# A change to a kernel

A Trainium2 kernel in raw Bass. Each change is traced through the code before it is run; then its result is given, and at the end why.

## The inputs

From the reference program:

~~~python
D_MODEL = 1024
BATCH = 1
SEQ = 512
DEPTH = 1
DEC_BATCH = 8
DEC_SEQ = 1
PAST_LEN = 1024
PAGE_SIZE = 128
N_GROUPS = 3
GROUP_WINDOWS = (128, 512, 2048)
GROUP_DILATIONS = (1, 4, 16)
HEADS_PER_GROUP = 8
HEAD_DIM = 64
ATTN_WIDTH = HEADS_PER_GROUP * HEAD_DIM
QKV_WIDTH = N_GROUPS * ATTN_WIDTH
CONV_CH = D_MODEL
CONV_WIDTH = 31
D_FF = 4 * D_MODEL
BLOCK = 128
IN_WIDTH = 3 * QKV_WIDTH + 2 * CONV_CH + 2 * D_MODEL
EPS = 1e-6
ATTN_SCALE = 1.0 / math.sqrt(HEAD_DIM)
kernel_name = "dilated_swa_conformer_conv_gated_hybrid_step"
_drawn_inputs = setup_inputs
def setup_inputs(seed: int = 0) -> dict:
    key = jax.random.key(seed)
    ks = jax.random.split(key, 24)
    f32 = jnp.float32
    nrm = lambda k, shape, scale: jax.random.normal(k, shape, f32) * scale
    inp = {}
    inp['x_prompt'] = nrm(ks[0], (BATCH, SEQ, D_MODEL), 1.0)
    inp['x_sample'] = nrm(ks[1], (DEC_BATCH, DEC_SEQ, D_MODEL), 1.0)
    for g in range(N_GROUPS):
        lb = min(GROUP_WINDOWS[g], PAST_LEN)
        shape = (DEPTH, DEC_BATCH, lb, HEADS_PER_GROUP, HEAD_DIM)
        inp['cache_k%d' % (g + 1)] = nrm(ks[2 + 2 * g], shape, 1.0)
        inp['cache_v%d' % (g + 1)] = nrm(ks[3 + 2 * g], shape, 1.0)
    inp['state_conv'] = nrm(ks[8], (DEPTH, DEC_BATCH, CONV_WIDTH - 1, CONV_CH), 0.5)
    inp['norm1_g'] = 1.0 + nrm(ks[9], (DEPTH, D_MODEL), 0.05)
    inp['w_in'] = nrm(ks[10], (DEPTH, D_MODEL, IN_WIDTH), D_MODEL ** -0.5)
    inp['q_norm_g'] = 1.0 + nrm(ks[11], (DEPTH, N_GROUPS, HEAD_DIM), 0.05)
    inp['k_norm_g'] = 1.0 + nrm(ks[12], (DEPTH, N_GROUPS, HEAD_DIM), 0.05)
    inp['conv_w'] = nrm(ks[13], (DEPTH, CONV_WIDTH, CONV_CH), CONV_WIDTH ** -0.5)
    inp['conv_b'] = nrm(ks[14], (DEPTH, CONV_CH), 0.01)
    inp['conv_ln_g'] = 1.0 + nrm(ks[15], (DEPTH, CONV_CH), 0.05)
    inp['conv_ln_b'] = nrm(ks[16], (DEPTH, CONV_CH), 0.01)
    inp['w_attn_out'] = nrm(ks[17], (DEPTH, ATTN_WIDTH, D_MODEL), ATTN_WIDTH ** -0.5)
    inp['w_conv_out'] = nrm(ks[18], (DEPTH, CONV_CH, D_MODEL), CONV_CH ** -0.5)
    inp['w_o'] = nrm(ks[19], (DEPTH, D_MODEL, D_MODEL), D_MODEL ** -0.5)
    inp['norm2_g'] = 1.0 + nrm(ks[20], (DEPTH, D_MODEL), 0.05)
    inp['w_ff1'] = nrm(ks[21], (DEPTH, D_MODEL, D_FF), D_MODEL ** -0.5)
    inp['w_ff2'] = nrm(ks[22], (DEPTH, D_FF, D_MODEL), D_FF ** -0.5)
    return inp
def setup_inputs(seed=0):
    import zlib
    import numpy as np
    out = dict(_drawn_inputs(seed))
    spreads = {}
    factors = {'q_norm_g': 8.0, 'conv_b': 8.0, 'conv_ln_g': 2.84, 'conv_ln_b': 8.0}
    for name, (base, spread) in spreads.items():
        noise = np.random.default_rng([zlib.crc32(name.encode()), seed]).standard_normal(out[name].shape)
        drawn = base * np.exp(spread * noise) if base else spread * noise
        out[name] = __import__('jax').numpy.asarray(drawn.astype(out[name].dtype))
    for name, factor in factors.items():
        out[name] = (out[name] * factor).astype(out[name].dtype)
    return out
~~~

## The kernel

This version passes the check below. Parts that the changes do not touch are left out, as marked.

~~~python
from contextlib import ExitStack
import concourse.bass as bass
from concourse import mybir
F32 = mybir.dt.float32
F32R = mybir.dt.float32r
I32 = mybir.dt.int32
ALU = mybir.AluOpType
ACT = mybir.ActivationFunctionType
AX = mybir.AxisListType
P = 128
D = 1024
KT = D // P
TP = 512
NB = TP // P
TS = 8
T = TP + TS
HT = T // 2
G = 3
HEADS = 8
E = 64
AW = HEADS * E
CW = 31
EPS = 1e-6
BIG = 1e30
HIGHEST = 3e38
RES = 4
RJ = TP // RES
DIL = (1, 4, 16)
CACHE = (128, 512, 1024)
SROWS = (128, 128, 67)
SKEYS = sum(SROWS)
COL_Q, COL_K, COL_V = 0, G * AW, 2 * G * AW
COL_GA = 3 * G * AW
COL_GB = COL_GA + D
COL_GATE_A = COL_GB + D
COL_GATE_C = COL_GATE_A + D
U_GLU = 0
U_QKV = U_GLU + 16
PER_T = 9 + 2
U_CGATE = U_QKV + 4 * PER_T
U_COUT = U_CGATE + 8
U_AOUT = U_COUT + 8
U_WO = U_AOUT + 4
U_FF = U_WO + 8
GLU_TAPS = 8
SQ_TREE = ((0, 1, 2, 0), (2, 3, 4, 0), (0, 2, 0, 2), (4, 5, 6, 0), (6, 7, 8, 0), (4, 6, 0, 5), (0, 4, 0, 6))
GATE_PARTS = ((2, 2), (2, 1), (2, 1), (1, 1))
TB_PER_T = 28
TAP_SLOTS = (1, 0, 0, 3, 3, 3, 4, 4, 7, 3, 4, 4, 4, 6)
def conv_schedule():
    taps = [(tile, tap) for tap in range(GLU_TAPS, CW) for tile in range(2)]
    cuts, at = [], 0
    for n in TAP_SLOTS:
        cuts.append(taps[at:at + n])
        at += n
    assert at >= len(taps)
    return cuts
def build_step(nc, x_prompt, x_sample, cache_k1, cache_v1, cache_k2, cache_v2, cache_k3, cache_v3,
# ... lines 59 to 65 left out
    def rows(a):
        return a[0].rearrange("b r h e -> b r (h e)")
    ctx = ExitStack()
    with ctx:
        def sem(name):
            return ctx.enter_context(nc.semaphore(name))
        BASE = 16512
        def place(name, shape, dt, at):
            size = 4
            for n in shape[1:]:
                size *= n
            at = (at + 31) // 32 * 32
            return nc.alloc_sbuf_tensor_at(name, shape, dt, offset=BASE + at), at + size
# ... lines 79 to 88 left out
        ident, pos = place("ident", [P, P], F32, pos)
# ... lines 90 to 98 left out
        NCV = CW + 4
# ... lines 100 to 103 left out
        s_small, pos = place("s_small", [P, 16], F32, pos)
# ... lines 105 to 109 left out
        UW = CW - 1 + T
# ... lines 111 to 114 left out
        QR = pos
# ... lines 116 to 123 left out
        state_sum, at = place("state_sum", [P, E], F32, at)
# ... lines 125 to 129 left out
        TQ = TP + G * TS
# ... lines 131 to 143 left out
        GEND = QR + 4 * 17656
# ... lines 145 to 153 left out
        SAMPLE_END = at
# ... lines 155 to 157 left out
        KB = at
# ... lines 159 to 166 left out
        GA = at
        gate_a, at = place("gate_a", [P, KT, T], F32, at)
        s_prob, at = place("s_prob", [TS * HEADS, SKEYS], F32, at)
# ... lines 170 to 172 left out
        SMALL = at
# ... lines 174 to 210 left out
        ps = ctx.enter_context(nc.psum_tensor("ps", [P, 8, 512], F32))
        SC_COL = 300
        def x_psum(i):
            if i < NB:
                return ps[:, 2 * i:2 * i + 2, :].rearrange("p h (k c) -> p (h k) c", k=4)
            return ps[:, 4, 0:KT * TS].rearrange("p (k c) -> p k c", k=KT)
        def pair(n):
            return ps[:, 2 * n:2 * n + 2, 0:HT]
        def halves(a):
            return a.rearrange("p (h c) -> p h c", h=2)
        gate_rows = nc.dram_tensor("gate_rows", [P, KT, T], F32).ap()
        scratch = nc.dram_tensor("new_qkv", [3, G * TS, AW], F32).ap()
        stat_store = nc.dram_tensor("stat_store", [4 * HEADS, 4, P], F32).ap()
        row_in = mask[0:32, :].rearrange("p (a c) -> p a c", a=4)
        def by_residue(a):
            return a.rearrange("p (r j) -> p j r", r=RES)
# ... lines 227 to 233 left out
        chan_in = sem("chan_in")
# ... lines 235 to 251 left out
        glu_sig_done = sem("glu_sig_done")
        u_done = sem("u_done")
        tap_done = sem("tap_done")
        sconv = sem("sconv")
# ... lines 256 to 315 left out
        s_exp = sem("s_exp")
        s_rs = sem("s_rs")
        s_pn = sem("s_pn")
# ... lines 319 to 362 left out
            def load(a, b, it, src, dst=None):
                sp.wait_ge(split_done, at_(a + 1, b, it))
                sp.dma_start(w_raw[a % 2][:, :, :] if dst is None else dst, src).then_inc(raw_full[a % 2], 16)
            def copy_rows(g, which, b, part=0, parts=1):
                src = rows((cache_k, cache_v)[which][g])
                dst = rows((sk, sv)[which][g])
                n = CACHE[g] - 1 if g < 2 else CACHE[g]
                skip = CACHE[g] - n
                r0, r1 = part * n // parts, (part + 1) * n // parts
                sp.dma_start(dst[bass.ds(b, 1), r0:r1, :], src[bass.ds(b, 1), skip + r0:skip + r1, :]).then_inc(copies, 16)
# ... lines 373 to 433 left out
        def qkv_pair(pe, unit, tt, t2):
            def cnt(per_t, n):
                return at_(per_t * t2 + n, 2 * per_t, tt)
            tb = [0]
            def bank():
                n = tb[0]
                tb[0] += 1
                pe.wait_ge(tb_free, cnt(TB_PER_T, n + 1))
                return 6 + n % 2
            def project(i):
                if i == 0:
                    if t2 or tt:
                        pe.wait_ge(exp_done, cnt(16, 0))
                elif i == 1:
                    pe.wait_ge(o_norm, cnt(2, 2))
                elif i == 2:
                    pe.wait_ge(gate_copied, cnt(2, 2))
                else:
                    pe.wait_ge(norm_done, cnt(6, i - 2))
                unit(U_QKV + PER_T * t2 + i, 2 * PER_T, tt, pair(i % 3), x_high, x_low).then_inc(unit_done, 1)
            gate_at = [0]
            def gate_parts(count):
                for _ in range(count):
                    f, k = gate_at[0] // KT, gate_at[0] % KT
                    gate_at[0] += 1
                    if k == 0:
                        pe.wait_ge(gate_copied, cnt(2, f + 2))
                    mm = unit(U_QKV + PER_T * t2 + 9 + f, 2 * PER_T, tt, pair(2), x_high, x_low, part=k)
                    if k == KT - 1:
                        mm.then_inc(unit_done, 1)
            def sums(i):
                pe.wait_ge(sq_split, cnt(6, i + 1))
                for h in range(2):
                    nb = bank()
                    for part in (sq_high, sq_low):
                        mm = pe.matmul(ps[:, nb, 0:HT], head_ones_r[:, :], part[:, i % 2, h * HT:(h + 1) * HT],
                                       start=part is sq_high, stop=part is sq_low)
                mm.then_inc(tb_full, 2)
            def kv_transposes(src):
                nb = bank()
                for blk in range(NB):
                    mm = pe.transpose(ps[:, nb, blk * P:(blk + 1) * P], src[:, blk * P:(blk + 1) * P], ident[:, :])
                mm.then_inc(tb_full, 1)
            def new_transposes():
                nb = bank()
                for n, rows_of in enumerate((qk[:, 0, TP:TQ], qk[:, G, TP:TQ], v_feat[:, 0, TP:TQ])):
                    mm = pe.transpose(ps[0:G * TS, nb, n * P:(n + 1) * P], rows_of, ident[:, :])
                mm.then_inc(tb_full, 1)
# ... lines 482 to 495 left out
            def turn(s):
                for hh in range(2):
                    pe.wait_ge(exp_done, cnt(16, 4 * s + 2 * hh + 2))
                    nb = bank()
                    for n in range(0 if s else 1, 4):
                        mm = pe.transpose(ps[:, nb, n * P:(n + 1) * P], probs[:, hh, n * P:(n + 1) * P], ident[:, :])
                    mm.then_inc(tb_full, 1)
            def attend(s):
                pe.wait_ge(tb_free, cnt(TB_PER_T, tb[0] + 2))
                here = slice(s * P, (s + 1) * P)
                for n, kb, g, nb, first, last in ((0, s - 1, 0, 2, True, False), (1, s, 0, 2, s == 0, True),
                                                  (2, s, 1, 3, True, False), (3, s, 2, 3, False, True)):
                    if kb < 0:
                        continue
                    for hh in range(2):
                        hp = slice(hh * E, (hh + 1) * E)
                        mm = pe.matmul(ps[hp, nb, here], v_tok[:, kb, g, hp], probs_t[:, hh, n * P:(n + 1) * P], start=first, stop=last)
                return mm
            for i in range(8):
                if i == 2:
                    pe.wait_ge(u_done, 8 + 2)
                project(i)
                if 1 <= i <= 6:
# ... lines 519 to 537 left out
            for s in range(NB):
# ... lines 539 to 543 left out
                if s + 1 == NB:
                    mm.then_inc(o_done, 1)
                    nb = bank()
                    pe.transpose(ps[0:32, nb, 0:P], stat[:, :], ident[:, :]).then_inc(tb_full, 1)
                gate_parts(GATE_PARTS[s][1])
            assert tb[0] == TB_PER_T and gate_at[0] == 2 * KT
        @block.tensor
        def _(pe):
            def unit(a, b, it, out, high, low, ready=None, k0=0, first=True, last=True, cols=None, part=None, hs=(0, 1)):
                if not part:
                    pe.wait_ge(split_done, at_(a + 1 + 2, b, it))
                wh, wl = w_high[a % 2], w_low[a % 2]
                nk = KT
                if cols is not None:
                    nk = 4
                    wh = wh[:, :, :].rearrange("p k n -> p (k n)").rearrange("p (k n) -> p k n", k=4)
                    wl = wl[:, :, :].rearrange("p k n -> p (k n)").rearrange("p (k n) -> p k n", k=4)
                for k in (range(nk) if part is None else (part,)):
                    if ready is not None:
                        ready(k)
                    n0 = 0 if cols is None else cols
                    for n, (w, x) in enumerate(((wh, high), (wh, low), (wl, high))):
                        for h in hs:
                            mm = pe.matmul(out[:, h, :], w[:, k, n0:n0 + P], x[:, k0 + k, h * HT:(h + 1) * HT],
                                           start=(first and k == 0 and n == 0), stop=(last and k == nk - 1 and n == 2))
                return mm
            pe.wait_ge(consts, 1)
            def x_transposes(i):
                n = P if i < NB else TS
                pe.wait_ge(x_scaled, i + 1)
                if i == NB:
                    pe.wait_ge(x_low_done, 3)
                for k in range(KT):
                    out = ps[:, 2 * i + k // 4, (k % 4) * P:(k % 4) * P + n] if i < NB else ps[:, 4, k * TS:(k + 1) * TS]
                    mm = pe.transpose(out, xn_tok[0:n, i % 2, k * P:(k + 1) * P], ident[0:n, 0:n])
                mm.then_inc(x_tr, 1)
            def warm(count):
                for n in range(count):
                    pe.transpose(ps[:, 7, 0:P], ident[:, :], ident[:, :])
# ... lines 583 to 586 left out
            warm(8)
            x_transposes(2)
            warm(18)
            pe.wait_ge(x_low_done, 3)
            unit(U_GLU, 0, 0, pair(0), x_high, x_low, hs=(0,))
            x_transposes(3)
            x_transposes(4)
            unit(U_GLU + 1, 0, 0, pair(1), x_high, x_low, hs=(0,))
            pe.wait_ge(x_low_done, 5)
            unit(U_GLU, 0, 0, pair(0), x_high, x_low, hs=(1,)).then_inc(unit_done, 1)
            pe.wait_ge(chan_in, 16 * 5)
            for k in range(KT):
                mm = pe.transpose(ps[:, 5, k * NCV:(k + 1) * NCV], chan_rows[:, k * P:(k + 1) * P], ident[0:NCV, 0:NCV])
            mm.then_inc(chan_tr, 1)
            unit(U_GLU + 1, 0, 0, pair(1), x_high, x_low, hs=(1,)).then_inc(unit_done, 1)
            pe.wait_ge(chan_done, 1)
            unit(U_GLU + 2, 0, 0, pair(2), x_high, x_low).then_inc(unit_done, 1)
            unit(U_GLU + 3, 0, 0, pair(3), x_high, x_low).then_inc(unit_done, 1)
            with pe.Fori(1, 3) as it:
                for j in range(4):
                    pe.wait_ge(u_done, at_(j // 2 + 1, 2, it))
                    unit(U_GLU + j, 4, it, pair(j), x_high, x_low).then_inc(unit_done, 1)
            for j in range(4):
                pe.wait_ge(u_done, j // 2 + 1 + 2 * 3)
                if j == 2:
                    pe.wait_ge(sconv, 2)
                    by_parity = ident[:, :].rearrange("p (n o) -> p n o", o=2)
                    for o in range(2):
                        mm = pe.matmul(ps[o * E:(o + 1) * E, 7, SC_COL:SC_COL + KT * TS], state_sum[:, :], by_parity[:, :, o], start=True, stop=True)
                    mm.then_inc(sconv, 1)
                unit(U_GLU + 12 + j, 0, 0, pair(j), x_high, x_low).then_inc(unit_done, 1)
            pe.wait_ge(u_done, 7 + 2)
            pe.wait_ge(head_ones_done, 1)
            for tt in range(2):
                for t2 in range(2):
                    qkv_pair(pe, unit, tt, t2)
            def tile(n, b, it):
                pe.wait_ge(tile_free, at_(n + 1, b, it))
                return pair(n % 2)
            pe.wait_ge(exp_done, 4 * 16)
            for j in range(8):
                if j == 1:
                    pe.wait_ge(o_norm, 2 + 8)
                unit(U_CGATE + j, 0, 0, tile(j, 0, 0), x_high, x_low).then_inc(unit_done, 1)
                if j == 0:
                    pe.wait_ge(gate_copied, 2 + 8)
                    pe.wait_ge(c_summed, 1 + KT)
                    for h in range(2):
                        for odd in range(2):
                            mm = pe.matmul(ps[:, 4 + h, 0:HT], ones[:, :], c_sum[:, odd, h * HT:(h + 1) * HT], start=odd == 0, stop=odd == 1)
                    mm.then_inc(mean_done, 1)
                if j == 1:
                    pe.wait_ge(tb_free, 2 + 4 * TB_PER_T)
                    for k in range(KT):
                        mm = pe.transpose(ps[0:CW - 1 + TS, 6 + k // 4, (k % 4) * P:(k % 4 + 1) * P],
                                          u_in[:, k, TP:UW], ident[:, :])
# ... lines 643 to 658 left out
                if j == 6:
                    pe.wait_ge(s_pn, 1)
                    at = 0
                    for g in range(G):
# ... lines 663 to 666 left out
            for j in range(8):
                unit(U_COUT + j, 0, 0, tile(8 + j, 0, 0), c_high, c_low,
                     ready=(lambda k: pe.wait_ge(c_low_done, k + 1)) if j == 0 else None).then_inc(unit_done, 1)
                if j == 1:
                    pe.wait_ge(s_ptc, 2)
# ... lines 672 to 698 left out
            for j in range(4):
                for c in range(2):
# ... lines 701 to 705 left out
                    mm = unit(U_AOUT + j, 0, 0, pair(n % 3), o_high, o_low, cols=c * P,
                              ready=(lambda k: pe.wait_ge(o_low_done, 1)) if n == 0 else None)
                    mm.then_inc(unit_done if c else half_done, 1)
                if j == 0:
# ... lines 710 to 721 left out
            with pe.Fori(0, 2) as it:
                for j in range(4):
                    unit(U_WO + j, 4, it, tile(24 + j, 4, it), c_high, c_low,
                         ready=(lambda k: pe.wait_ge(m_low, k + 1)) if j == 0 else None).then_inc(unit_done, 1)
            for c in range(2):
                base = U_FF + 32 * c
                tiles = 32 + 24 * c
                if c == 0:
                    for j in range(4):
                        unit(base + j, 0, 0, tile(tiles + j, 0, 0), x_high, x_low,
                             ready=(lambda k: pe.wait_ge(hn_low, k + 1)) if j == 0 else None).then_inc(unit_done, 1)
                        if j == 0:
                            pe.wait_ge(hss_sum, KT + 2)
# ... lines 735 to 741 left out
                def ff2(it):
                    for j in range(4):
                        n = j // 2
                        if j % 2 == 0:
                            out = tile(tiles + 16 + n, 2, it)
                        mm = unit(base + 16 + j, 4, it, out, hid_high, hid_low, k0=8 * (j % 2), first=(j % 2 == 0), last=(j % 2 == 1),
                                  ready=(lambda k: pe.wait_ge(hid_lo, 16 * c + 8 * (j % 2) + k + 1)) if n == 0 else None)
                        mm.then_inc(unit_done, 1)
                def y_transposes(n, b, it):
                    pe.wait_ge(tile_free, at_(tiles + 16 + n + 1 + 2, b, it))
                    pe.wait_ge(y_copied, at_(n + 1, b, it))
                    for blk in range(NB):
                        pe.transpose(ps[:, 4 + n % 2, blk * P:(blk + 1) * P], y_feat[:, n % 2, blk * P:(blk + 1) * P], ident[:, :])
                    pe.transpose(ps[0:TS, 6 + n % 2, 0:P], y_feat[:, n % 2, TP:T], ident[:, :]).then_inc(y_tr, 1)
                if c == 0:
                    with pe.Fori(0, 4) as it:
                        ff2(it)
                else:
                    def ff2_last(b, it, with_prev):
                        for j in range(4):
                            n = j // 2
                            if j % 2 == 0:
                                out = tile(tiles + 16 + n, b, it)
                            mm = unit(base + 16 + j, 2 * b, it, out, hid_high, hid_low, k0=8 * (j % 2), first=(j % 2 == 0), last=(j % 2 == 1),
                                      ready=(lambda k: pe.wait_ge(hid_lo, 16 * c + 8 * (j % 2) + k + 1)) if n == 0 else None)
                            mm.then_inc(unit_done, 1)
                            if j == 2:
                                y_transposes(0, b, it)
                            if j == 0 and with_prev:
                                y_transposes(-1, b, it)
# ... lines 772 to 775 left out
        def ln_silu(act, k):
            act.wait_ge(ln_scaled, k + 1)
            act.activation(conv[:, k, :], conv[:, k, :], ACT.Silu, scale=chan[:, k, C_LNG:C_LNG + 1],
                           bias=chan[:, k, C_LNB:C_LNB + 1]).then_inc(silu_done, 1)
            act.wait_ge(silu_done, k + 1)
            act.activation(c_high[:, k, :], conv[:, k, :], ACT.Copy).then_inc(c_high_done, 1)
        def act_pair(act, cast, done, tt, t2):
            def cnt(per_t, n):
                return at_(per_t * t2 + n, 2 * per_t, tt)
            def next_cast(i):
                cast(U_QKV + PER_T * t2 + i + 2, 2 * PER_T, tt)
            tb = [0]
            def copy_bank(dst, np_, ncols, view=None):
                n = tb[0]
                tb[0] += 1
                act.wait_ge(tb_full, cnt(TB_PER_T, n + 1))
                src = ps[0:np_, 6 + n % 2, 0:ncols]
                if view:
                    src = src.rearrange("p (b c) -> p b c", c=P)
                return act.activation(dst, src, ACT.Copy)
            def root(i):
                tb[0] += 2
                act.wait_ge(tb_full, cnt(TB_PER_T, tb[0]))
                act.activation(halves(rstd[:, i % 2, :]), ps[:, 6:8, 0:HT], ACT.Ln, scale=1.0 / E, bias=eps_col[:, :]).then_inc(tb_free, 2)
                act.wait_ge(tb_free, cnt(TB_PER_T, tb[0] + 2))
                act.activation(rstd[:, i % 2, :], rstd[:, i % 2, :], ACT.Exp, scale=-0.5).then_inc(rs_done, 1)
            for i in range(9):
                if i == 8:
                    act.wait_ge(rows_free, cnt(1, 1))
                    copy_bank(k_tok[:, :, 0, :], P, 512, True).then_inc(tb_free, 1)
                    copy_bank(k_tok[:, :, 1, :], P, 512, True).then_inc(tb_free, 1)
                if i < 8:
                    next_cast(i)
# ... lines 809 to 827 left out
            def exponent(s, parts=range(4)):
                for n in parts:
                    hh, y = n // 2, n % 2
                    c0, c1 = (2 * P, 4 * P) if y else (0 if s else P, 2 * P)
                    col = y * 8 + hh * 4 + s
                    if y == 0:
                        act.wait_ge(max_done, cnt(16, 4 * s + 2 * hh + 2))
                    act.activation(probs[:, hh, c0:c1], ps[:, hh, c0:c1], ACT.Exp, scale=-1.0, bias=stat[:, col:col + 1],
                                   accum_out=stat[:, 16 + col:17 + col]).then_inc(exp_done, 1)
            def gate_copy(f):
                next_cast(9 + f)
                act.activation(halves(gate_stage[:, f, :]), pair(2), ACT.Copy).then_inc(gate_copied, 1)
# ... lines 840 to 864 left out
            def cast(a, b, it):
                act.wait_ge(raw_full[a % 2], at_(16 * (a // 2 + 1), 8 * b, it))
                act.wait_ge(unit_done, at_(a + 1, b, it))
                act.activation(w_high[a % 2][:, :, :], w_raw[a % 2][:, :, :], ACT.Copy).then_inc(cast_done, 1)
            def done(a, b, it):
                act.wait_ge(unit_done, at_(a + 1 + 2, b, it))
# ... lines 871 to 873 left out
            def x_square(i):
                n = P if i < NB else TS
                act.wait_ge(x_in[i], 16)
                if i:
                    act.wait_ge(x_sq, i)
                act.activation(junk[0:n, :], x_tok[0:n, i, :], ACT.Square, accum_out=x_ss[0:n, i:i + 1]).then_inc(x_sq, 1)
                act.wait_ge(x_var, i + 1)
                act.activation(x_rstd[:, i:i + 1], x_rstd[:, i:i + 1], ACT.Sqrt).then_inc(x_sd, 1)
            def x_round(i):
                n = P if i < NB else TS
                act.wait_ge(x_tr, i + 1)
                act.activation(x_high[:, :, i * P:i * P + n], x_psum(i), ACT.Copy).then_inc(x_high_done, 1)
# ... lines 886 to 912 left out
            def ln_square(k):
                act.wait_ge(centred, k + 1)
                act.activation(ln_sq[:, k, :], conv[:, k, :], ACT.Square).then_inc(csq_done, 1)
# ... lines 916 to 1007 left out
                    def y_copy(n):
                        act.wait_ge(y_tr, n + 1)
                        if n >= 2:
                            act.wait_ge(y_out[n % 2], 32 * (n // 2))
                        act.activation(y_tok[:, n % 2, :, :].rearrange("p b c -> p (b c)"), ps[:, 4 + n % 2, :], ACT.Copy).then_inc(y_half, 1)
                        act.activation(ys_tok[:, n % 2, :], ps[0:TS, 6 + n % 2, 0:P], ACT.Copy).then_inc(y_copied, 1)
# ... lines 1014 to 1019 left out
        def x_part(dve, i):
            n = P if i < NB else TS
            dve.wait_ge(x_high_done, i + 1)
            dve.tensor_tensor(x_low[:, :, i * P:i * P + n], x_psum(i),
                              x_high[:, :, i * P:i * P + n].bitcast(F32), ALU.subtract).then_inc(x_low_done, 1)
        def tap(dve, n, k, before):
            dst = conv[:, bass.ds(n, 1), 0:TP].rearrange("p o c -> p (o c)")
            src = u_in[:, bass.ds(n, 1), k:k + TP].rearrange("p o c -> p (o c)")
            w = chan[:, bass.ds(n, 1), k:k + 1].rearrange("p o c -> p (o c)")
            if k == 0:
                dve.tensor_scalar(dst, src, w, chan[:, bass.ds(n, 1), C_BIAS:C_BIAS + 1].rearrange("p o c -> p (o c)"),
                                  ALU.mult, ALU.add).then_inc(tap_done, 1)
            else:
                dve.wait_ge(tap_done, before)
                dve.scalar_tensor_tensor(dst, src, w, dst, ALU.mult, ALU.add).then_inc(tap_done, 1)
        def c_part(dve, k):
            dve.wait_ge(c_high_done, k + 1)
            dve.tensor_tensor(c_low[:, k, :], conv[:, k, :], c_high[:, k, :].bitcast(F32), ALU.subtract).then_inc(c_low_done, 1)
        def dve_pair(dve, split, tt, t2, glu_taps):
            def cnt(per_t, n):
                return at_(per_t * t2 + n, 2 * per_t, tt)
            t = 2 * tt + t2
            def dots(t, step):
# ... lines 1043 to 1048 left out
                if step != 1:
                    dve.wait_ge(k2_in if step else k01_in, 32 * (t + 1))
                    dve.wait_ge(q2_in if step else q01_in, 32 * (t + 1))
                    dve.tensor_tensor(keys, keys, queries, ALU.mult).then_inc(kq_done, 1)
                if step:
                    dve.wait_ge(kq_done, 2 * t + step)
# ... lines 1055 to 1059 left out
            def taps(slot):
                for tile, k in cuts[slot]:
                    n = tt * 4 + 2 * t2 + tile
                    before = at_(8 * GLU_TAPS + per_t * t2 + made[0] - 1, 2 * per_t, tt)
                    tap(dve, n, k, before)
                    made[0] += 1
            def norm(i):
                dve.wait_ge(rs_done, cnt(6, i + 1))
                gain = qk_gain[:, i:i + 1]
                if i % G == 0:
                    dve.scalar_tensor_tensor(halves(qk[:, i, 0:T]), pair(i % 3), gain, halves(rstd[:, i % 2, :]),
                                             ALU.mult, ALU.mult).then_inc(norm_done, 1)
                else:
                    n, to, rs = 2 * (i % 3), by_residue(qk[:, i, 0:TP]), rstd[:, i % 2, :]
# ... lines 1074 to 1077 left out
                    dve.scalar_tensor_tensor(qk[:, i - i % G, TP + i % G * TS:TP + (i % G + 1) * TS], ps[:, n + 1, TP - HT:HT], gain, rs[:, TP:T],
                                             ALU.mult, ALU.mult).then_inc(norm_done, 1)
            for i in range(8):
                split(U_QKV + PER_T * t2 + i + 2, 2 * PER_T, tt)
# ... lines 1082 to 1095 left out
            def maximum(s):
                dve.wait_ge(scores, cnt(4, s + 1))
                dve.memset(s_small[:, 2:3], 0.0)
                for n in range(4):
                    hh, y = n // 2, n % 2
                    c0, c1 = (2 * P, 4 * P) if y else (0 if s else P, 2 * P)
                    col = y * 8 + hh * 4 + s
                    dve.tensor_tensor_reduce(ps[:, hh, c0:c1], ps[:, hh, c0:c1], mask[:, c0:c1], 1.0,
                                             HIGHEST, ALU.add, ALU.min, stat[:, col:col + 1]).then_inc(max_done, 1)
# ... lines 1105 to 1118 left out
        def _(dve):
            def split(a, b, it):
                dve.wait_ge(cast_done, at_(a + 1, b, it))
                dve.tensor_tensor(w_low[a % 2][:, :, :], w_raw[a % 2][:, :, :], w_high[a % 2][:, :, :].bitcast(F32),
                                  ALU.subtract).then_inc(split_done, 1)
            def done(a, b, it):
                dve.wait_ge(unit_done, at_(a + 1 + 2, b, it))
            for i, (s, n) in enumerate(((split_done, 2), (unit_done, 2), (tile_free, 2), (tb_free, 2),
                                        (o_norm, 2), (u_done, 2), (y_copied, 2), (rows_free, 1))):
                dve.memset(credit[:, i:i + 1], 0.0).then_inc(s, n)
            dve.memset(s_small[:, 3:4], 0.0).then_inc(gate_copied, 2)
            dve.memset(s_small[:, 0:1], 0.0).then_inc(hid_done, 2)
            dve.memset(s_small[:, 1:2], 0.0).then_inc(hss_sum, 2)
            dve.memset(x_ss[:, :], 1.0).then_inc(dve_c, 1)
            dve.wait_ge(dve_c, 1)
            def x_variance(i):
                dve.wait_ge(x_sq, i + 1)
                dve.tensor_scalar(x_rstd[:, i:i + 1], x_ss[:, i:i + 1], 1.0 / D, EPS, ALU.mult, ALU.add).then_inc(x_var, 1)
            def x_scale(i):
                n = P if i < NB else TS
                if i >= 2:
                    dve.wait_ge(x_tr, i - 1)
                dve.scalar_tensor_tensor(xn_tok[0:n, i % 2, :], x_tok[0:n, i, :], x_rinv[0:n, i:i + 1], gain1[0:n, :],
                                         ALU.mult, ALU.mult).then_inc(x_scaled, 1)
            def x_inverse(i):
                x_variance(i)
                dve.wait_ge(x_sd, i + 1)
                dve.reciprocal(x_rinv[:, i:i + 1], x_rstd[:, i:i + 1]).then_inc(x_rs, 1)
                dve.wait_ge(x_rs, i + 1)
            x_inverse(0)
# ... lines 1149 to 1165 left out
            dve.wait_ge(qkg_in, 16 * 12)
            dve.tensor_scalar(qk_gain[:, 0:G], qk_gain[:, 0:G], -E ** -0.5, None, ALU.mult).then_inc(mask_done, 1)
            dve.wait_ge(chan_done, 1)
            dve.wait_ge(pool_c, 12)
            dve.tensor_copy(head_ones_r[:, :], head_ones[:, :]).then_inc(head_ones_done, 1)
            dve.wait_ge(sel_done, 1)
            for r in (0, 32):
                dve.tensor_copy(head_sel_r[r:r + 32, :, :], head_sel[:, :, :]).then_inc(head_sel_done, 1)
            dve.tensor_scalar(dist_mod[:, :], dist[:, :], DIL[2] // DIL[1] - 1, None, ALU.bitwise_and).then_inc(mask_done, 1)
            dve.wait_ge(mask_done, 2)
            dve.tensor_scalar(mod_mask[:, :], dist_mod[:, :], 0.0, BIG, ALU.is_gt, ALU.mult).then_inc(mask_done, 1)
            dve.wait_ge(mask_done, 3)
            dve.tensor_tensor(mask[:, 3 * P:4 * P], mod_mask[:, :], mask[:, 2 * P:3 * P], ALU.max).then_inc(mask_done, 1)
            dve.tensor_reduce(quarter[:, :], ident[0:32, 0:32].rearrange("p (h b) -> p b h", b=NB), AX.X, ALU.add).then_inc(mask_done, 1)
            dve.wait_ge(mask_done, 5)
            sc = conv[:, :, TP:T]
            last_b = bass.AP(chan, CW - 1, [[KT * NCV, P], [NCV, KT], [0, TS]])
            bias_b = bass.AP(chan, C_BIAS, [[KT * NCV, P], [NCV, KT], [0, TS]])
            HALF = GLU_TAPS // 2
            def glu_taps(slot):
                first = slot * GLU_TAPS - HALF if slot else 0
                tiles = [(n, k0) for n, k0 in ((slot, 0), (slot - 1, HALF)) if 0 <= n < KT]
                for i in range(HALF):
                    for c, (n, k0) in enumerate(tiles):
                        tap(dve, n, k0 + i, first + len(tiles) * (i - 1) + c + 1)
            for u in range(16):
                split(U_GLU + u + 2, 0, 0)
                n = u // 2
                if u % 2:
                    dve.wait_ge(glu_sig_done, n + 1)
                    dve.tensor_tensor(halves(u_in[:, n, CW - 1:UW]), pair(u % 4 - 1), halves(glu_sig[:, n % 2, :]), ALU.mult).then_inc(u_done, 1)
                    dve.wait_ge(u_done, n + 1 + 2)
                    glu_taps(n)
                if u == 11:
                    dve.wait_ge(sconv, 1)
                    dve.tensor_reduce(state_sum[:, :], state_rows[:, :, :].rearrange("p r e -> p e r"), AX.X, ALU.add).then_inc(sconv, 1)
            dve.tensor_tensor(glu_sig[:, 0, 0:64].rearrange("p (k b) -> p k b", k=KT), u_in[:, :, CW - 1 + TP:UW], last_b, ALU.mult).then_inc(sconv, 1)
            dve.wait_ge(sconv, 4)
            dve.tensor_tensor(sc, ps[:, 7, SC_COL:SC_COL + KT * TS].rearrange("p (b k) -> p k b", k=KT), bias_b, ALU.add).then_inc(sconv, 1)
            dve.wait_ge(sconv, 5)
            dve.tensor_tensor(sc, sc, glu_sig[:, 0, 0:64].rearrange("p (k b) -> p k b", k=KT), ALU.add).then_inc(sconv, 1)
            for tt in range(2):
                for t2 in range(2):
                    dve_pair(dve, split, tt, t2, glu_taps)
            for j in range(8):
                split(U_CGATE + j + 2, 0, 0)
                if j in (0, 1):
                    dve.wait_ge(mean_done, 1)
                    for k in range(4 * j, 4 * (j + 1)):
                        dve.tensor_tensor(halves(conv[:, k, :]), halves(conv[:, k, :]), ps[:, 4:6, 0:HT], ALU.subtract).then_inc(centred, 1)
                if j in (1, 2):
                    for n in range(4 * j - 4, 4 * j if j == 1 else 4 * j - 1):
                        a, b, need, made = SQ_TREE[n]
                        if need:
                            dve.wait_ge(csq_done, need)
                        if made:
                            dve.wait_ge(csq_sum, made)
                        dve.tensor_tensor(ln_sq[:, a, :], ln_sq[:, a, :], ln_sq[:, b, :], ALU.add).then_inc(csq_sum, 1)
                if j == 4:
                    dve.wait_ge(s_tr, 1)
                    dve.tensor_reduce(s_small[0:64, 4:5], ps[0:64, 4, 0:SKEYS], AX.X, ALU.min).then_inc(s_mx, 1)
                if j == 3:
                    dve.wait_ge(ln_rs, 1)
                if j in (3, 4):
                    for k in range(4 * (j - 3), 4 * (j - 2)):
                        dve.tensor_tensor(conv[:, k, :], conv[:, k, :], ln_rstd[:, :], ALU.mult).then_inc(ln_scaled, 1)
                if j >= 5:
                    dve.wait_ge(row_w_done, 1)
                    for k in range(3 * (j - 5), min(3 * (j - 4), KT)):
                        c_part(dve, k)
                if j == 2:
                    dve.wait_ge(ut_done, 1)
                    dve.wait_ge(rows_in, 16)
                    near, shift = row_in[:, 0, :], row_mix[:, 2, :].rearrange("p (j r) -> p j r", r=RES)
                    far_m, far_l = by_residue(row_in[:, 1, :]), by_residue(row_in[:, 3, :])
                    far_e = row_mix[:, 1, :].rearrange("p (j r) -> p j r", r=RES)
                    dve.tensor_tensor(shift, near.rearrange("p (j r) -> p j r", r=RES), far_m, ALU.min).then_inc(row_step, 1)
                    dve.wait_ge(row_step, 1)
                    dve.tensor_tensor(row_mix[:, 0, :], row_mix[:, 2, :], near, ALU.subtract).then_inc(row_step, 1)
                    dve.tensor_tensor(far_e, shift, far_m, ALU.subtract).then_inc(row_step, 1)
                if j == 4:
                    dve.wait_ge(row_exp, 1)
                    total = row_mix[:, 2, :]
                    dve.tensor_tensor(total.rearrange("p (j r) -> p j r", r=RES), far_e, far_l, ALU.mult).then_inc(row_step, 1)
                    dve.tensor_tensor(row_mix[:, 3, :], row_mix[:, 0, :], row_in[:, 2, :], ALU.mult).then_inc(row_step, 1)
                    dve.wait_ge(row_step, 5)
                    dve.tensor_tensor(total, total, row_mix[:, 3, :], ALU.add).then_inc(row_step, 1)
                    dve.wait_ge(row_step, 6)
                    dve.reciprocal(total, total).then_inc(row_step, 1)
                    dve.wait_ge(row_step, 7)
                    for b in range(NB):
                        for y in range(2):
                            w = dve.scalar_tensor_tensor(row_w[:, y, b, :], row_mix[:, y, :], quarter[:, b:b + 1], total, ALU.mult, ALU.mult)
                    w.then_inc(row_w_done, 1)
                if j == 5:
                    dve.wait_ge(s_exp, 1)
                    dve.reciprocal(s_small[0:64, 7:8], s_small[0:64, 6:7]).then_inc(s_rs, 1)
                    dve.wait_ge(s_rs, 1)
                    dve.tensor_scalar(s_prob[:, :], s_prob[:, :], s_small[0:64, 7:8], None, ALU.mult).then_inc(s_pn, 1)
                if j == 5:
                    dve.wait_ge(conv_out, 32)
                    dve.memset(s_prob_t[:, :, :, :], 0.0).then_inc(s_zero, 1)
            for j in range(8):
                if j == 0:
                    dve.wait_ge(tile_free, 8 + 2)
                split(U_COUT + j + 2, 0, 0)
                if j == 0:
                    flat = row_w[:, :, :, :].rearrange("p y b c -> p y (b c)")
                    dve.wait_ge(c_low_done, 2)
                    dve.tensor_copy(row_w_r[0:32, :, :], flat).then_inc(row_w_split, 1)
                    dve.wait_ge(row_w_split, 1)
                    dve.tensor_tensor(row_w_r[32:64, :, :], flat, row_w_r[0:32, :, :].bitcast(F32), ALU.subtract).then_inc(row_w_split, 1)
                done(U_COUT + j, 0, 0)
                gc = halves(gate_c[:, j, :])
                dve.wait_ge(gate_full, j + 1)
                dve.tensor_tensor(gc, pair(j % 2), gc, ALU.mult).then_inc(tile_free, 1)
                if 1 <= j <= NB:
                    p = j - 1
                    near, away = attn[:, p, 0:TP], far[p % 2][:, p // 2, :]
                    dve.wait_ge(w_spread, j)
                    dve.tensor_tensor(near, near, ps[:, 6, :], ALU.mult).then_inc(row_step, 1)
                    dve.tensor_tensor(away, away, ps[:, 7, :], ALU.mult).then_inc(row_step, 1)
                    dve.wait_ge(row_step, 7 + 2 * j)
                    dve.tensor_tensor(near, near, away, ALU.add).then_inc(mixed, 1)
# ... lines 1290 to 1295 left out
            for j in range(4):
                for n in (2 * j, 2 * j + 1):
# ... lines 1298 to 1301 left out
                    else:
                        dve.wait_ge(half_done, j + 1)
                    dve.tensor_tensor(ga, pair(n % 3), ga, ALU.mult).then_inc(tile_free, 1)
                split(U_AOUT + j + 2, 0, 0)
                for n in (2 * j, 2 * j + 1):
                    dve.wait_ge(m_high, n + 1)
                    dve.tensor_tensor(c_low[:, n, :], gate_a[:, n, :], c_high[:, n, :].bitcast(F32), ALU.subtract).then_inc(m_low, 1)
            with dve.Fori(0, 2) as it:
                for j in range(4):
# ... lines 1311 to 1318 left out
                    dve.scalar_tensor_tensor(x_low[:, n, :].rearrange("p o c -> p (o c)"), h_feat[:, n, :].rearrange("p o c -> p (o c)"),
                                             chan[:, n, C_N2:C_N2 + 1].rearrange("p o c -> p (o c)"),
                                             x_high[:, n, :].bitcast(F32).rearrange("p o c -> p (o c)"), ALU.mult, ALU.subtract).then_inc(hn_low, 1)
            for c in range(2):
                base = U_FF + 32 * c
                def ff1(b, it):
                    for j in range(4):
                        split(base + j + 2, b, it)
                        if c == 0 and b == 0 and j == 0:
                            dve.wait_ge(hss_done, 1)
                            dve.tensor_scalar(halves(h_rs2[:, :]), ps[:, 4:6, 0:HT], EPS, None, ALU.add).then_inc(h_rs, 1)
                            dve.wait_ge(h_rs, 1)
                            dve.reciprocal(h_rs2[:, :], h_rs2[:, :]).then_inc(h_rs, 1)
                            dve.wait_ge(h_rs, 2)
                        dve.wait_ge(rsq_done, at_(16 * c + j + 1, b, it))
                        dve.tensor_tensor(hid[:, j % 2, :], relu[:, j % 2, :], h_rs2[:, :], ALU.mult).then_inc(hid_done, 1)
                        dve.wait_ge(hid_hi, at_(16 * c + j + 1, b, it))
                        n = bass.ds(it * b + j, 1)
# ... lines 1337 to 1361 left out
        def _(pool):
            made = [0]
            def link(ins):
                made[0] += 1
                ins.then_inc(pool_c, 1)
                pool.wait_ge(pool_c, made[0])
# ... lines 1368 to 1374 left out
            pool.memset(ones[:, :], 1.0 / D).then_inc(consts, 1)
            link(pool.memset(head_ones[:, :], 0.0))
            link(pool.memset(head_ones[0:E, 0:E], 1.0))
            link(pool.memset(head_ones[E:P, E:P], 1.0))
            link(pool.memset(mask[:, :], 0.0))
            pool.memset(u_in[:, :, 0:CW - 1], 0.0).then_inc(pool_c, 1)
            pool.affine_select(out=mask[:, 0:P], in_=mask[:, 0:P], compare_op=ALU.is_ge, fill=BIG, base=0,
                               pattern=[[1, P]], channel_multiplier=-1).then_inc(pool_c, 1)
            for c0 in (P, 2 * P):
                pool.affine_select(out=mask[:, c0:c0 + P], in_=mask[:, c0:c0 + P], compare_op=ALU.is_ge, fill=BIG, base=0,
                                   pattern=[[-1, P]], channel_multiplier=1).then_inc(pool_c, 1)
            pool.iota(dist[:, :], pattern=[[-1, P]], base=P, channel_multiplier=1).then_inc(pool_c, 1)
            made[0] += 5
            for half in range(2):
                hp = slice(half * E, (half + 1) * E)
                for g in range(G):
                    pool.dma_start(qk_gain[hp, g:g + 1], q_norm_g[0, g].rearrange("(e o) -> e o", o=1)).then_inc(qkg_in, 16)
                    pool.dma_start(qk_gain[hp, G + g:G + g + 1], k_norm_g[0, g].rearrange("(e o) -> e o", o=1)).then_inc(qkg_in, 16)
            by_head_sel = head_sel[:, :, :].rearrange("p t (h e) -> p (t h) e", e=E)
            link(pool.memset(head_sel[:, :, :], 1.0))
            link(pool.affine_select(out=by_head_sel, in_=by_head_sel, compare_op=ALU.is_ge, fill=0.0, base=0,
                                    pattern=[[-NB, HEADS], [0, E]], channel_multiplier=1))
            pool.affine_select(out=by_head_sel, in_=by_head_sel, compare_op=ALU.is_ge, fill=0.0, base=NB - 1,
                               pattern=[[NB, HEADS], [0, E]], channel_multiplier=-1).then_inc(sel_done, 1)
            pool.wait_ge(chan_in, 16 * 5)
            for b in range(TS):
                pool.dma_start(state_rows[b * 16:(b + 1) * 16, :, :], state_conv[0, b].rearrange("r (q e) -> q r e", e=E)).then_inc(state_in, 16)
                pool.dma_start(tap_rows[b * 16:(b + 1) * 16, :, :], conv_w[0, 0:CW - 1].rearrange("r (q e) -> q r e", e=E)).then_inc(tap_rows_in, 16)
            pool.wait_ge(state_in, 16 * TS)
            pool.wait_ge(tap_rows_in, 16 * TS)
            pool.tensor_tensor(state_rows[:, :, :], state_rows[:, :, :], tap_rows[:, :, :], ALU.mult).then_inc(sconv, 1)
            def cache_tile(src, g):
                a = rows(src[g])
                if g == 0:
                    return a.rearrange("b r c -> r b c")
                d = DIL[g]
                return a.rearrange("b (r d) c -> r d b c", d=d)[:, 0, :, :]
            pool.wait_ge(sconv, 6)
            pool.memset(c_sum[:, :, :], 0.0).then_inc(c_summed, 1)
            qrow, krow, vrow = scratch[0], scratch[1], scratch[2]
            def by_group(a):
                return a.rearrange("(g b) c -> g b c", g=G)
            def load_keys(t):
                col = slice(t * P, (t + 1) * P)
                for g in range(2):
                    pool.dma_start(k01[:, g, :, :], cache_tile(cache_k, g)[:, :, col]).then_inc(k01_in, 16)
                pool.dma_start(k2[0:64, :, :], cache_tile(cache_k, 2)[:, :, col]).then_inc(k2_in, 16)
            def load_queries(t):
                at, step = qrow.offset + t * P, TS * AW
                for g in range(2):
                    pool.dma_start(q01[:, g, :, :], bass.AP(qrow.tensor, at + g * step, [[0, P], [AW, TS], [1, P]])).then_inc(q01_in, 16)
                pool.dma_start(q2[0:64, :, :], bass.AP(qrow.tensor, at + 2 * step, [[0, 64], [AW, TS], [1, P]])).then_inc(q2_in, 16)
                col = slice(t * P, (t + 1) * P)
                pool.dma_start(q2[64:67, :, :], by_group(qrow)[:, :, col]).then_inc(q2_in, 16)
                pool.dma_start(k2[64:67, :, :], by_group(krow)[:, :, col]).then_inc(k2_in, 16)
            def sum_channels(t):
                pool.wait_ge(tap_done, 8 * GLU_TAPS + 2 * (CW - GLU_TAPS) * (t + 1))
                pool.wait_ge(c_summed, 2 * t + 1)
                pool.tensor_tensor(pool_mark[:, 1:2], eps_col[:, :], eps_col[:, :], ALU.mult).then_inc(pool_c, 1)
                for odd in range(2):
                    pool.tensor_tensor(c_sum[:, odd, :], c_sum[:, odd, :], conv[:, bass.ds(t * 2 + odd, 1), :].rearrange("p o c -> p (o c)"),
                                       ALU.add).then_inc(c_summed, 1)
            load_keys(0)
            for t in range(4):
# ... lines 1439 to 1464 left out
                pool.wait_ge(stat_stored, 96 * t + 96)
                pool.tensor_tensor(pool_mark[:, 0:1], eps_col[:, :], eps_col[:, :], ALU.mult).then_inc(rows_free, 1)
                if t < 3:
                    pool.wait_ge(s_red, 2 * (t + 1))
# ... lines 1469 to 1511 left out
def at_(a, b=0, it=0):
    return a + b * it if b else a
_INS = ['x_prompt', 'x_sample', 'cache_k1', 'cache_v1', 'cache_k2', 'cache_v2', 'cache_k3', 'cache_v3', 'state_conv',
        'norm1_g', 'w_in', 'q_norm_g', 'k_norm_g', 'conv_w', 'conv_b', 'conv_ln_g', 'conv_ln_b', 'w_attn_out',
        'w_conv_out', 'w_o', 'norm2_g', 'w_ff1', 'w_ff2']
_OUTS = [(1, TP, D), (TS, 1, D),
# ... lines 1518 to 1521 left out
def kernel(**inputs):
# ... lines 1523 to 1528 left out
    for name in _INS:
        a = _np.ascontiguousarray(inputs[name])
        arrays[f"in_{name}_dram"] = a
        args.append(nc.dram_tensor(f"in_{name}_dram", a.shape, _mybir.dt.from_np(a.dtype), kind="ExternalInput").ap())
    for i, shape in enumerate(_OUTS):
        args.append(nc.dram_tensor(f"out_{i}_dram", shape, _mybir.dt.float32, kind="ExternalOutput").ap())
# ... lines 1535 to 1538 left out
~~~

## The check

Each version is built for the chip and then run in the instruction-level simulator with its race detector on. The run must end, and the outputs must be finite and agree with the reference within bounds. A version can fail by a data race, a semaphore race, a deadlock, NaN or inf, wrong values, a read of memory that it has not written, or a refusal by the build. The simulator fills memory that was never written with NaN and refuses most reads of bytes that still belong to an earlier tile.

## Change 1, to the kernel above

~~~diff
--- before.py
+++ after.py
@@ -608,13 +608,12 @@
                     unit(U_GLU + j, 4, it, pair(j), x_high, x_low).then_inc(unit_done, 1)
             for j in range(4):
                 pe.wait_ge(u_done, j // 2 + 1 + 2 * 3)
-                if j == 2:
-                    pe.wait_ge(sconv, 2)
-                    by_parity = ident[:, :].rearrange("p (n o) -> p n o", o=2)
-                    for o in range(2):
-                        mm = pe.matmul(ps[o * E:(o + 1) * E, 7, SC_COL:SC_COL + KT * TS], state_sum[:, :], by_parity[:, :, o], start=True, stop=True)
-                    mm.then_inc(sconv, 1)
                 unit(U_GLU + 12 + j, 0, 0, pair(j), x_high, x_low).then_inc(unit_done, 1)
+            pe.wait_ge(sconv, 2)
+            by_parity = ident[:, :].rearrange("p (n o) -> p n o", o=2)
+            for o in range(2):
+                mm = pe.matmul(ps[o * E:(o + 1) * E, 7, SC_COL:SC_COL + KT * TS], state_sum[:, :], by_parity[:, :, o], start=True, stop=True)
+            mm.then_inc(sconv, 1)
             pe.wait_ge(u_done, 7 + 2)
             pe.wait_ge(head_ones_done, 1)
             for tt in range(2):
@@ -1229,6 +1228,11 @@
                 if j in (3, 4):
                     for k in range(4 * (j - 3), 4 * (j - 2)):
                         dve.tensor_tensor(conv[:, k, :], conv[:, k, :], ln_rstd[:, :], ALU.mult).then_inc(ln_scaled, 1)
+                if j == 5:
+                    dve.wait_ge(s_exp, 1)
+                    dve.reciprocal(s_small[0:64, 7:8], s_small[0:64, 6:7]).then_inc(s_rs, 1)
+                    dve.wait_ge(s_rs, 1)
+                    dve.tensor_scalar(s_prob[:, :], s_prob[:, :], s_small[0:64, 7:8], None, ALU.mult).then_inc(s_pn, 1)
                 if j >= 5:
                     dve.wait_ge(row_w_done, 1)
                     for k in range(3 * (j - 5), min(3 * (j - 4), KT)):
@@ -1257,11 +1261,6 @@
                         for y in range(2):
                             w = dve.scalar_tensor_tensor(row_w[:, y, b, :], row_mix[:, y, :], quarter[:, b:b + 1], total, ALU.mult, ALU.mult)
                     w.then_inc(row_w_done, 1)
-                if j == 5:
-                    dve.wait_ge(s_exp, 1)
-                    dve.reciprocal(s_small[0:64, 7:8], s_small[0:64, 6:7]).then_inc(s_rs, 1)
-                    dve.wait_ge(s_rs, 1)
-                    dve.tensor_scalar(s_prob[:, :], s_prob[:, :], s_small[0:64, 7:8], None, ALU.mult).then_inc(s_pn, 1)
                 if j == 5:
                     dve.wait_ge(conv_out, 32)
                     dve.memset(s_prob_t[:, :, :, :], 0.0).then_inc(s_zero, 1)
@@ -1396,8 +1395,9 @@
                                     pattern=[[-NB, HEADS], [0, E]], channel_multiplier=1))
             pool.affine_select(out=by_head_sel, in_=by_head_sel, compare_op=ALU.is_ge, fill=0.0, base=NB - 1,
                                pattern=[[NB, HEADS], [0, E]], channel_multiplier=-1).then_inc(sel_done, 1)
-            pool.wait_ge(chan_in, 16 * 5)
             for b in range(TS):
+                if b % 2 == 0:
+                    pool.wait_ge(u_done, b // 2 + 1 + 2)
                 pool.dma_start(state_rows[b * 16:(b + 1) * 16, :, :], state_conv[0, b].rearrange("r (q e) -> q r e", e=E)).then_inc(state_in, 16)
                 pool.dma_start(tap_rows[b * 16:(b + 1) * 16, :, :], conv_w[0, 0:CW - 1].rearrange("r (q e) -> q r e", e=E)).then_inc(tap_rows_in, 16)
             pool.wait_ge(state_in, 16 * TS)
~~~

### Trace

1. Hunks in order.
 - Tensor hunk: the two `state_sum` matmuls into `ps[o * E:(o + 1) * E, 7, SC_COL:SC_COL + KT * TS]` move from before unit 14 to after unit 15. They touch bank 7, columns 300:364, and semaphore `sconv`.
 - Vector hunks: the `s_exp` / `s_rs` / `s_pn` block at j == 5 moves ahead of the `c_part` calls of the same j. It touches `s_small` columns 6 and 7 and `s_prob`.
 - Pool hunk: `pool.wait_ge(chan_in, 16 * 5)` goes. For b = 0, 2, 4, 6 the loop waits `u_done` at 3, 4, 5, 6 before the DMAs into `state_rows` and `tap_rows`.

2. Pool hunk: can the new waits be met? `u_done` starts with a credit of 2 from the Vector memset and gains 1 for each odd u. After u = 1 it is 3, after u = 3 it is 4, after u = 7 it is 6. The first Vector wait that needs Pool in return is `dve.wait_ge(sconv, 1)` at u == 11, after the increment to 8. Values 3 to 6 all come earlier. Pool's `qkg_in`, `sel_done` and `pool_c` work is issued before the loop, so what Vector waits for before its u loop is still available. No cycle appears.

3. Does losing the `chan_in` wait lose an order? `u_done` = 3 requires `glu_sig_done` 1, and the tile 0 product reads pair(0) and the sigmoid of pair(1). Unit 1's final half (`hs=(1,)`) carries its `unit_done` and is issued on PE after `pe.wait_ge(chan_in, 16 * 5)` and the `chan_rows` transposes. The Trainium skill's TensorE page states that matmuls start and complete in program order, so unit 1 done implies the chan loads landed and their transposes read them. The Vector tap code also waits `chan_done` before its loop. The new wait is thus stronger than the old one, and a possible alias between `chan_rows` and the new rows is covered.

4. `state_in` and `tap_rows_in` still reach 16 * 8 = 128 with full waits, so the `tensor_tensor` on Pool reads landed rows. `sconv` then goes 0 to 1. Vector's reduction waits 1 and makes it 2. PE waits 2. This chain stays unambiguous: no third increment can precede the second, as the next Vector increment comes after its whole u loop.

5. After the loop Vector increments `sconv` through the `last_b` product, and PE increments it after the matmuls. The two may come in either order, but `dve.wait_ge(sconv, 4)` needs both, because pool + reduction + PE + product = 4. The later steps reach 5 and 6. The read of `ps[:, 7, SC_COL:...]` on Vector is therefore after the moved matmuls. Data flow holds, and no deadlock arises: PE waits only for `sconv` 2, issued by Vector at u == 11. Vector's u = 15 work does not need the moved matmuls.

6. Bank 7 in the old position. At j == 2 PE had waited `u_done` at 2 // 2 + 1 + 6 = 8, that is 2 + 6 tiles. Tile 5 was units 10 and 11, and unit 11 is in pair(11 % 4) = pair(3), banks 6 and 7. Its product waits `glu_sig_done` 6, so the sigmoid read of pair(3) was complete. Unit 15, the next writer of pair(3), was not issued. Nothing else touched bank 7 during those matmuls.

7. Bank 7 in the new position. For j == 3, PE waits `u_done` 3 // 2 + 1 + 6 = 8 and runs unit 15: `unit(U_GLU + 12 + j, 0, 0, pair(j), ...)` writes `ps[:, 6:8, 0:260]` and increments `unit_done`. Then come `pe.wait_ge(sconv, 2)` and the two matmuls into bank 7, columns 300:364, partitions 0:64 and 64:128.

8. Who reads pair(3) after unit 15? At u = 15 Vector computes with `pair(u % 4 - 1)`, which is pair(2), times `glu_sig`, after `glu_sig_done` 8. The odd unit's output, pair(3), must feed that sigmoid. The Scalar line that does it is left out, but the printed operands leave only pair(3) as its source. That read spans banks 6 and 7 on all 128 partitions and is released by unit 15's `unit_done`.

9. Does anything order the moved matmuls after that sigmoid? `sconv` 2 was earned at u == 11, four units earlier. The next wait, `pe.wait_ge(u_done, 7 + 2)`, is 9, which covers only tile 6, and it stands after the matmuls. Tile 7's `u_done` 10 is waited only at i == 2 in the pair code. So no semaphore stands between the Scalar read of bank 7 and the TensorE write of bank 7.

10. Are disjoint columns a defence? Columns 0:260 and 300:364 share no byte. The Trainium skill's PSUM page states that two engines on one bank and quadrant at the same time collide even at disjoint columns, that hardware does not arbitrate, and that the reader mostly gets wrong data. All four quadrants are shared here. The suspicion follows through to an unordered bank conflict.

11. Timing: unit 15's `unit_done` frees Scalar at the moment PE goes on to the two short matmuls. A Scalar cast may come first and let them finish in practice, but that is luck of the schedule, not an order. The accumulate bits do no harm: `start=True` clears bank 7's bits, yet unit 15's group has stopped.

12. Vector hunk: `s_exp` is Scalar work that depends on `s_mx`, made by Vector at j == 4. Could Scalar be held before it by `c_part`? The printed waits on `c_low_done` are PE's in `U_COUT` and Vector's own, both later than j == 5. The reciprocal is followed by `dve.wait_ge(s_rs, 1)` before `s_small[0:64, 7:8]` is used as a scalar, so that read-after-write is closed. `s_prob_t` is still zeroed after `conv_out`. PE takes `s_pn` at j == 6, and the removed implication covered only SBUF work of `c_part`. This move closes on the printed lines.

13. Weighing: Pool's waits and the `s_pn` move hold. The moved sample matmuls write bank 7 with no order against the Scalar read of pair(3) from unit 15. The absence of order holds on every schedule, while actual overlap depends on timing. The forecast is a report of a PSUM bank conflict as a data race.

Verdict before the run: it fails with a data race (chance of passing: 10 in 100).

### Result

The version failed with a data race.

~~~text
PsumBankConflict: PSUM bank conflict (core 0): Activation READ(ps) and the earlier PE WRITE(ps) both use PSUM bank 7, partitions 0-31, and nothing orders them: the earlier instruction is PE instruction #877 and engine Activation is only synchronized with PE instructions through #876.
Prior Instruction I-2013 :  PE Matmult wait:S[sconv]>=2 out=[dt.float32@ps_set+3884:[[4096, 64], [1, 64]]] in=[dt.float32@ident_57_set:[[128, 128], [2, 64]], dt.float32@state_sum_85_set:[[64, 128], [1, 64]]] start_tensor_calc=True stop_tensor_calc=True tile_size=(128, 64) tile_position=(0, 0) 
Current Instruction I-7837 : ACT Activation wait:S[u_done]>=R[Activation_tmp_7834] out=[dt.float32@glu_sig_101_set+520:[[1040, 128], [1, 520]]] in=[dt.float32@ps_set+3072:[[4096, 128], [512, 2], [1, 260]], 0, 1, 0] func=ActivationFunctionType.Sigmoid  update:S[glu_sig_done]++1
~~~

## Trying a fix

Step 9 found it: PE #877, the first moved matmul, waits only `sconv` 2, while the sigmoid reading banks 6 and 7 knows PE through #876, unit 15. Tile 7's sigmoid makes `glu_sig_done` 8, so a wait for that before the matmuls supplies the missing order directly.

~~~diff
--- before.py
+++ after.py
@@ -610,4 +610,5 @@
                 pe.wait_ge(u_done, j // 2 + 1 + 2 * 3)
                 unit(U_GLU + 12 + j, 0, 0, pair(j), x_high, x_low).then_inc(unit_done, 1)
+            pe.wait_ge(glu_sig_done, 8)
             pe.wait_ge(sconv, 2)
             by_parity = ident[:, :].rearrange("p (n o) -> p n o", o=2)
~~~

The wait puts both matmuls after the last sigmoid read of pair(3). That sigmoid needs unit 15, already issued, and earlier products on Vector, none of which needs the matmuls, so no cycle appears. Vector still waits `sconv` 4 before reading bank 7, and all counts stay. The remaining risk is a hidden fault in the Pool row loads or the `s_pn` move, where left-out placements and Scalar lines matter; that risk looks small. Chance of passing: 88 in 100.

The patched version passed the check.

The run confirms that waiting for the last sigmoid cures the bank conflict and leaves the counts sound in the simulator (it was not run on a chip). The matmuls give up any overlap with that sigmoid, and unit 16 now queues behind it too; the change's three parts stay. Waiting for `u_done` 10 there would also do, with Vector's last product as extra order. The Pool waits and the `s_pn` move were not tested alone, and their left-out lines stay unseen.

## Why change 1 failed

The Trainium skill's PSUM page says that two engines on one bank and quadrant collide even at disjoint columns, that nothing arbitrates, and that readers mostly get wrong data. A chip is harmed whenever the accesses overlap. Before the change, `u_done` 8 at j == 2 put unit 11's sigmoid before the matmuls, and unit 15's `unit_done`, later in PE's queue, put the last sigmoid after them.

The trace in hindsight. The forecast was right; steps 7 to 10 decided it and hold. Recounted, `u_done` 3 to 6 for b = 0 to 6, `u_done` 8 at j == 2 and j == 3, and `sconv` 4 as pool, reduction, PE and product all agree with the code.

Step 8 inferred the left-out sigmoid line, and I-7837 confirms it. Step 11's Scalar cast coming first is a guess and stays open. Step 12 rests partly on left-out Scalar work for `s_exp`; the patched version keeps the Pool waits and the moved `s_pn` block and passes, which settles that doubt for the simulator.

To carry over. When a matmul is moved within a PE queue, list every read or write by another engine of the PSUM bank and quadrants that it writes, and check that each is ordered before or after it. Disjoint columns in the same bank and quadrants do not replace that order.
